# A change to a kernel

A Trainium2 kernel in raw Bass. Each change is traced through the code before it is run; then its result is given, and at the end why.

## The inputs

From the reference program:

~~~python
D_MODEL = 1024
BATCH = 1
SEQ = 512
DEPTH = 1
CHUNK = 64
NORM_EPS = 1e-6
D_FF = 2816
RWKV_HEADS = 16
RWKV_HEAD_DIM = 64
D_RWKV = RWKV_HEADS * RWKV_HEAD_DIM
DECAY_LORA = 64
AAA_LORA = 64
GATE_LORA = 128
GN_EPS = RWKV_HEAD_DIM * 1e-5
ATT_HEADS = 16
ATT_HEAD_DIM = 64
D_ATT = ATT_HEADS * ATT_HEAD_DIM
IDX_HEADS = 8
IDX_HEAD_DIM = 64
INDEX_TOPK = 256
Q_BLOCK = 128
RWKV_COLS = (D_RWKV, D_RWKV, D_RWKV, DECAY_LORA, AAA_LORA, GATE_LORA)
DSA_COLS = (D_ATT, D_ATT, D_ATT, IDX_HEADS * IDX_HEAD_DIM, IDX_HEAD_DIM, IDX_HEADS)
GATE_COLS = (D_MODEL, D_MODEL)
D_SHIFT = sum(RWKV_COLS)
D_IN = sum(RWKV_COLS) + sum(DSA_COLS) + sum(GATE_COLS)
kernel_name = "hybrid_rwkv7_dsa_macaron_block"
_drawn_inputs = setup_inputs
def setup_inputs(seed: int = 0) -> dict:
    key = jax.random.key(seed)
    keys = jax.random.split(key, 32)
    counter = [0]
    def next_key():
        kk = keys[counter[0]]
        counter[0] += 1
        return kk
    def normal(shape, scale):
        return scale * jax.random.normal(next_key(), shape, jnp.float32)
    def gain(shape):
        return 1.0 + normal(shape, 0.05)
    L = DEPTH
    return {
        'x': normal((BATCH, SEQ, D_MODEL), 1.0),
        'ffn1_norm': gain((L, D_MODEL)),
        'ffn1_w_gate': normal((L, D_MODEL, D_FF), D_MODEL ** -0.5),
        'ffn1_w_up': normal((L, D_MODEL, D_FF), D_MODEL ** -0.5),
        'ffn1_w_down': normal((L, D_FF, D_MODEL), D_FF ** -0.5),
        'mix_norm': gain((L, D_MODEL)),
        'w_in': normal((L, D_MODEL, D_IN), D_MODEL ** -0.5),
        'time_mix': jax.random.uniform(next_key(), (L, D_SHIFT), jnp.float32),
        'decay_lora': normal((L, DECAY_LORA, D_RWKV), 0.5 * DECAY_LORA ** -0.5),
        'decay_base': normal((L, D_RWKV), 1.0) - 1.0,
        'aaa_lora': normal((L, AAA_LORA, D_RWKV), 0.5 * AAA_LORA ** -0.5),
        'aaa_base': normal((L, D_RWKV), 0.5),
        'gate_lora': normal((L, GATE_LORA, D_RWKV), GATE_LORA ** -0.5),
        'k_k': 0.85 + normal((L, D_RWKV), 0.05),
        'k_a': gain((L, D_RWKV)),
        'r_k': normal((L, RWKV_HEADS, RWKV_HEAD_DIM), 0.1),
        'gn_weight': gain((L, D_RWKV)),
        'gn_bias': normal((L, D_RWKV), 0.01),
        'w_out_rwkv': normal((L, D_RWKV, D_MODEL), D_RWKV ** -0.5),
        'w_out_attn': normal((L, D_ATT, D_MODEL), D_ATT ** -0.5),
        'w_out': normal((L, D_MODEL, D_MODEL), D_MODEL ** -0.5),
        'ffn2_norm': gain((L, D_MODEL)),
        'ffn2_w_gate': normal((L, D_MODEL, D_FF), D_MODEL ** -0.5),
        'ffn2_w_up': normal((L, D_MODEL, D_FF), D_MODEL ** -0.5),
        'ffn2_w_down': normal((L, D_FF, D_MODEL), D_FF ** -0.5),
        'final_norm': gain((D_MODEL,)),
    }
def setup_inputs(seed=0):
    import zlib
    import numpy as np
    out = dict(_drawn_inputs(seed))
    spreads = {}
    factors = {'decay_lora': 3.526,
     'k_k': 27.494,
     'k_a': 3.677,
     'gn_weight': 4.157,
     'gn_bias': 23.648,
     'ffn2_norm': 2.869}
    for name, (base, spread) in spreads.items():
        noise = np.random.default_rng([zlib.crc32(name.encode()), seed]).standard_normal(out[name].shape)
        drawn = base * np.exp(spread * noise) if base else spread * noise
        out[name] = jnp.asarray(drawn.astype(out[name].dtype))
    for name, factor in factors.items():
        out[name] = (out[name] * factor).astype(out[name].dtype)
    return out
~~~

## The kernel

This version passes the check below. Parts that the changes do not touch are left out, as marked.

~~~python
from contextlib import ExitStack
import numpy as np
import concourse.bass as bass
import concourse.mybir as mybir
F32 = mybir.dt.float32
F32R = mybir.dt.float32r
ALU = mybir.AluOpType
ACT = mybir.ActivationFunctionType
AX = mybir.AxisListType
P = 128
T = 512
D = 1024
KD = D // P
D_FF = 2816
NF = D_FF // P
CH = 64
NCH = T // CH
HEADS = 16
HD = 64
PAIRS = HEADS // 2
# ... lines 21 to 28 left out
NEG = -3.0e38
# ... lines 30 to 33 left out
FIRST, _at, USES, _use = {}, 0, {}, 0
for _n, _c in PHASES:
    FIRST[_n] = _at
# ... lines 37 to 47 left out
C_ID, C_ONE, C_HEAD, C_STRICT, C_INCL, C_SCAN, C_VIS, C_EPS, NCST = 0, 128, 256, 384, 512, 640, 1152, 1280, 1282
class Tally:
    def __init__(self, sem):
        self.sem, self.base, self.n, self.turn, self.per = sem, 0, 0, 0, 0
# ... lines 52 to 57 left out
    def enter(self, turn, per):
        self.base, self.n, self.turn, self.per = self.base + self.n, 0, turn, per
    def leave(self, turns):
        assert self.n == self.per, (self.n, self.per)
        self.base, self.n, self.turn, self.per = self.base + self.per * turns, 0, 0, 0
def build(nc, x_in, ws, par_in, cst_in, lora_in, glora_in, out, sa_dram, sb_dram, rw_dram, l_dram, pd_dram,
          t11_dram):
    with ExitStack() as ctx:
# ... lines 66 to 77 left out
        whi = fixed("whi", [P, 2, 8, P], F32R)
        wlo = fixed("wlo", [P, 2, 8, P], F32R)
        par = fixed("par", [P, NPAR])
        cst = fixed("cst", [P, NCST + 1])
        warm = cst[:, NCST:NCST + 1]
# ... lines 83 to 89 left out
        ident, ones, headsum = cst[:, C_ID:C_ID + P], cst[:, C_ONE:C_ONE + P], cst[:, C_HEAD:C_HEAD + P]
        strict, incl = cst[:, C_STRICT:C_STRICT + P], cst[:, C_INCL:C_INCL + P]
# ... lines 92 to 94 left out
        hhi = at("hhi", [P, KD, T], F32R, R0)
        hlo = at("hlo", [P, KD, T], F32R, R0 + 16 * K)
        yhi = at("yhi", [P, KD, T], F32R, R0 + 118 * K)
        ylo = at("ylo", [P, KD, T], F32R, R0 + 134 * K)
# ... lines 99 to 154 left out
        state = [bd("state0"), bd("state1")]
        m_x, m_u, m_g, m_p, vt, bt, kt = [bd(n) for n in ("m_x", "m_u", "m_g", "m_p", "vt", "bt", "kt")]
        m_ak, m_rb, m_rk = bd("m_ak"), bd("m_rb"), bd("m_rk")
# ... lines 158 to 171 left out
        bank = [ctx.enter_context(nc.psum_tensor(f"bank{n}", [P, T], F32)) for n in range(8)]
        def sem(name):
            return ctx.enter_context(nc.semaphore(name))
        loaded = [sem(f"loaded{n}") for n in range(4)]
        hi_ready, lo_ready, block_done = sem("hi_ready"), sem("lo_ready"), sem("block_done")
        taken = [sem(f"taken{n}") for n in range(4)]
# ... lines 178 to 182 left out
        n_hn, h_hi, h_lo = sem("n_hn"), sem("h_hi"), sem("h_lo")
        silu_ready, prod_ready, act_hi, act_lo = sem("silu_ready"), sem("prod_ready"), sem("act_hi"), sem("act_lo")
# ... lines 185 to 190 left out
        shifted, kq_ready, kq_sq, kk_ss, kk_norm = (sem("shifted"), sem("kq_ready"), sem("kq_sq"), sem("kk_ss"),
# ... lines 192 to 198 left out
        logit, negmax, exped, prob_ready = sem("logit"), sem("negmax"), sem("exped"), sem("prob_ready")
        ptr, pt_taken, pv_done, y_hi, y_lo = sem("ptr"), sem("pt_taken"), sem("pv_done"), sem("y_hi"), sem("y_lo")
        c_cleared, c_loaded = [sem("c_clear0"), sem("c_clear1")], [sem("c_loaded0"), sem("c_loaded1")]
# ... lines 202 to 208 stand in the diff
        sga_loaded, sgb_loaded, merged, g_loaded = sem("sga_loaded"), sem("sgb_loaded"), sem("merged"), sem("g_loaded")
        settled = sem("settled")
        out_ready, out_kept = sem("out_ready"), sem("out_kept")
# ... lines 212 to 214 left out
        def begin_at_one(engine, *sems):
            for s in sems:
                engine.sem_inc(s, 1)
# ... lines 218 to 220 left out
        def _(sp):
# ... lines 222 to 227 left out
            def stream(turns):
                with sp.Fori(*turns) as i:
                    for u in range(4):
                        sp.wait_ge(lo_ready, 4 * i + u - 3)
# ... lines 232 to 270 left out
        def _(pool):
            def low_parts(turns):
                with pool.Fori(*turns) as i:
                    for u in range(4):
                        pool.wait_ge(hi_ready, 4 * i + u + 1)
                        nc.gpsimd.tensor_tensor(wlo[:, u % 2, :, :], raw[:, u, :, :],
                                                whi[:, u % 2, :, :].bitcast(F32), ALU.subtract).then_inc(lo_ready, 1)
# ... lines 278 to 280 left out
            low_parts((0, FIRST["ob"] // 4))
# ... lines 282 to 285 left out
            pool.wait_ge(block_done, 1 + FIRST["ob"])
# ... lines 287 to 289 left out
            with pool.Fori(1, NCH) as c:
# ... lines 291 to 296 left out
            low_parts((FIRST["ob"] // 4, NBLK // 4))
        @block.scalar
        def _(act):
            def split(first, per, i, u):
                b = first + u
                act.wait_ge(loaded[b % 4], 16 * (b // 4 + 1) + 4 * per * i)
                if b >= 2 or per:
                    act.wait_ge(block_done, b + per * i)
                nc.scalar.copy(whi[:, b % 2, :, :], raw[:, b % 4, :, :]).then_inc(hi_ready, 1)
# ... lines 306 to 311 stand in the diff
                    else:
                        act.wait_ge(x_done, src_ready + k + 1)
                    nc.scalar.activation(sq[:, k, :], x[:, k, :], ACT.Square).then_inc(n_sq, 1)
                if src_ready is None:
                    act.wait_ge(params, 32)
                    split(0, 0, 0, 0)
                act.wait_ge(n_mean, which + 1)
                nc.scalar.activation(rms[:, :], bank[4][:, 0:NQ], ACT.Sqrt, scale=1.0 / D,
# ... lines 320 to 325 stand in the diff
            def feed(name, j0):
                b0 = FIRST[name]
                def quad(i, last):
                    for jj in range(2):
                        u = 2 * jj
                        act.wait_ge(block_done, 1 + b0 + u + 1 + 4 * i)
                        nc.scalar.activation(silu_g[:, :], bank[u][:, :], ACT.Silu).then_inc(silu_ready, 1)
                        split(b0, 4, i, u + 2)
                        if not (last and jj):
                            split(b0, 4, i, u + 3)
# ... lines 336 to 342 stand in the diff
            def down(name, last):
                b0 = FIRST[name]
                if not last:
                    with act.Fori(0, 2) as i:
                        for u in range(12):
                            split(b0, 12, i, u + 1)
                else:
                    for u in range(2 * 12 - 1):
                        split(b0, 0, 0, u + 1)
            begin_at_one(act, pt_taken, sa_kept, sb_kept, v_kept, kr_kept, ab_kept, l_kept, l_out, c_ys, c_av)
            norm(0, None)
            feed("f1", 0)
            down("d1", False)
            norm(1, 0)
# ... lines 357 to 363 stand in the diff
                elif u == 4:
                    nc.scalar.copy(ik[:, :], bank[0][:, :]).then_inc(taken[0], 1)
                elif u == 5:
                    nc.scalar.mul(iwt[:, :], bank[1][:, :], IW_SCALE).then_inc(taken[1], 1)
                else:
                    nc.scalar.copy(shl[:, u - 6, 1:T + 1], bank[u - 4][:, :]).then_inc(taken[u - 4], 1)
            act.wait_ge(lx_raw, 2)
            nc.scalar.activation(lx[0:64, :], shd[0:64, 0, :], ACT.Tanh).then_inc(lx_ready, 1)
            nc.scalar.copy(lx[64:128, :], shd[64:128, 0, :]).then_inc(lx_ready, 1)
# ... lines 373 to 381 left out
            for n in range(2 * KD):
                m, which = n // 2, n % 2
                act.wait_ge(lora_mm, n + 1)
                nc.scalar.activation((zs, az)[which][:, m, :], bank[4 + n % 4][:, :], ACT.Sigmoid,
                                     bias=gain(("decay_base", "aaa_base")[which], m)).then_inc(lora_ready, 1)
            def finish_decays(p):
                act.wait_ge(kk_ss, p + 1)
                nc.scalar.activation(t_sq[:, :], bank[4][:, :], ACT.Sqrt).then_inc(kk_norm, 1)
                act.wait_ge(scanned, p + 1)
                nc.scalar.activation(t_e[:, :], t_s[:, :], ACT.Exp, scale=DECAY_C).then_inc(decays, 1)
                nc.scalar.activation(t_sm[:, :], t_sm[:, :], ACT.Exp, scale=-DECAY_C).then_inc(decays, 1)
                nc.scalar.activation(t_s[:, :], t_s[:, :], ACT.Exp, scale=-DECAY_C).then_inc(decays, 1)
                act.dma_start(rw_dram[p, 4, :, :], t_v[:, :]).then_inc(v_kept, 16)
            def keep_pair(p):
                act.wait_ge(prepped, p + 1)
                act.dma_start(rw_dram[p, 2:4, :, :].rearrange("j p t -> p j t"), kr[:, :, :]).then_inc(kr_kept, 16)
                for j, buf in enumerate((a_l, b_l)):
                    for h in range(2):
                        o = HD * h
                        act.dma_start(rw_dram[p, j, o:o + HD, :].rearrange("p (c t) -> p c t", c=NCH),
                                      buf[o:o + HD, :, o:o + HD]).then_inc(ab_kept, 16)
                act.wait_ge(l_kept, 1 + 32 * p)
                for n in range(2):
                    act.wait_ge(l_mm, 2 * p + n + 1)
                    nc.scalar.copy(lst[:, 4 * n:4 * n + 4, :], bank[5 + n][:, :].rearrange("p (n s) -> p n s", n=4))\
# ... lines 407 to 409 left out
                    o = HD * h
                    act.dma_start(l_dram[p, h].rearrange("c t s -> t c s"), lst[o:o + HD, :, o:o + HD])\
                        .then_inc(l_kept, 16)
# ... lines 413 to 421 stand in the diff
                    if s < 3:
                        if s == 0:
                            act.wait_ge(zeroed, 1)
                        if p_before is not None:
                            act.wait_ge(shifted, 1 + 3 * p_before + (2, 1, 3)[s])
                        nc.scalar.copy(sh[:, s, 1:T + 1], bank[s][:, :]).then_inc(taken[s], 1)
                    if s == 2:
# ... lines 429 to 434 stand in the diff
                        act.dma_start(sa_dram[p, :, :], gt[:, :]).then_inc(sa_kept, 16)
# ... lines 436 to 444 stand in the diff
                    settle(act)
                    if s == 0:
                        nc.scalar.activation(qa[:, p, :], bank[0][:, :], ACT.Copy, scale=HD ** -0.5).then_inc(taken[0], 1)
                    elif s == 1:
                        nc.scalar.copy(ka[:, p, :], bank[1][:, :]).then_inc(taken[1], 1)
                    elif s == 2:
                        if first:
# ... lines 452 to 457 stand in the diff
                        nc.scalar.activation(gt[:, :], bank[3][:, :], ACT.Sigmoid).then_inc(taken[3], 1)
                        act.wait_ge(taken[3], 1 + t0 + 1 + p)
                        act.dma_start(sb_dram[p, :, :], gt[:, :]).then_inc(sb_kept, 16)
                        if first:
                            act.wait_ge(kr_kept, 1 + 16 * PAIRS)
                            act.wait_ge(v_kept, 1 + 16 * PAIRS)
# ... lines 464 to 469 stand in the diff
            attention_pair(0, True)
            attention_pair(1, False)
            act.wait_ge(l_kept, 1 + 32 * PAIRS)
            act.dma_start(ls[:, :, :], l_dram.rearrange("n h c t s -> (n h c) t s")).then_inc(ls_loaded, 16)
            with act.Fori(2, PAIRS - 1) as i:
                fetch_table(ACT.Sigmoid)
# ... lines 476 to 482 left out
            with act.Fori(0, NCH) as c:
                fetch_table(ACT.Exp)
# ... lines 485 to 499 stand in the diff
                    for n in range(3):
                        act.wait_ge(ptr, 1 + 3 * it + n + 1)
                        if n < 2:
                            nc.scalar.copy(probt[:, n, P * n:T], bank[4 + n][:, 0:P * (4 - n)]).then_inc(pt_taken, 1)
                        else:
                            nc.scalar.copy(probt[:, 2, 2 * P:T], bank[6][:, 0:2 * P]).then_inc(pt_taken, 1)
                            nc.scalar.copy(probt[:, 3, 3 * P:T], bank[6][:, 2 * P:3 * P]).then_inc(pt_taken, 1)
                    act.wait_ge(c_x, it + 1)
                    nc.scalar.copy(m_x[:, :, :], bank[2][:, :].rearrange("p (n s) -> p n s", n=4)).then_inc(c_xs, 1)
                    act.wait_ge(pv_done, 1 + it + 1)
                    settle(act)
                    nc.scalar.copy(yhi[o:o + HD, c, :], bank[7][o:o + HD, :]).then_inc(y_hi, 1)
                    act.wait_ge(c_y, it + 1)
                    settle(act)
                    for h in range(2):
                        nc.scalar.copy(yo[HD * h:HD * h + HD, 4 * g:4 * g + 4, bass.ds(CH * c, CH)],
                                       bank[0][HD * h:HD * h + HD, :].rearrange("p (n s) -> p n s", n=4)
                                       [:, :, HD * h:HD * h + HD]).then_inc(c_ys, 1)
            act.wait_ge(v_copied, PAIRS)
            act.wait_ge(y_lo, 1 + HEADS)
# ... lines 520 to 526 stand in the diff
            act.dma_start(sga[:, :, :], sa_dram.rearrange("k p t -> p k t")).then_inc(sga_loaded, 16)
            b0 = FIRST["ob"]
            def square(p):
                act.wait_ge(p_diff, p + 1)
                nc.scalar.activation(g_q[:, :], g_d[:, p % 2, :], ACT.Square).then_inc(p_sq, 1)
            for p in range(PAIRS):
                if p == 0:
                    square(0)
                act.wait_ge(p_ss, p + 1)
                nc.scalar.activation(g_r[:, :], bank[5][:, :], ACT.Sqrt, scale=1.0 / HD,
# ... lines 537 to 543 stand in the diff
                    act.dma_start(krv[:, p % 2, :, :], rw_dram[p + 2, 2:5, :, :].rearrange("j p t -> p j t"))\
# ... lines 545 to 557 stand in the diff
            norm(3, 2 * KD)
        @block.vector
        def _(dve):
            step = Tally(dve_step)
            def chain(ins):
                dve.wait_ge(dve_step, step.mark(ins))
            def low_part(h0, k):
                dve.wait_ge(h_hi, h0 + k + 1)
                nc.vector.tensor_tensor(hlo[:, k, :], hn[:, k, :], hhi[:, k, :].bitcast(F32), ALU.subtract)\
                    .then_inc(h_lo, 1)
            def norm(which, name, h0):
                ssum, total = ssums[which], squares[which]
                for k in range(1, KD):
                    dve.wait_ge(n_sq, which * KD + k + 1)
                    src = sq[:, 0, :] if k == 1 else ssum[:, :]
                    if k < KD - 1:
                        chain(nc.vector.tensor_tensor(ssum[:, :], src, sq[:, k, :], ALU.add))
                    else:
                        nc.vector.tensor_tensor(total[:, :], src, sq[:, k, :], ALU.add).then_inc(n_sum, 1)
                dve.wait_ge(n_sd, which + 1)
                chain(nc.vector.reciprocal(rms[:, :], rms[:, :]))
# ... lines 579 to 581 left out
                dve.wait_ge(n_spread, which + 1)
                for k in range(KD):
                    dst = outt[:, k, :] if which == 3 else hn[:, k, :]
# ... lines 585 to 594 stand in the diff
                    for jj in range(2):
                        dve.wait_ge(silu_ready, j0 + jj + 1 + 2 * i)
                        dve.wait_ge(block_done, 1 + b0 + 2 * jj + 2 + 4 * i)
                        dve.wait_ge(act_lo, 1 + j0 + jj + 2 * i)
                        nc.vector.tensor_tensor(prod[:, :], silu_g[:, :], bank[2 * jj + 1][:, :], ALU.mult)\
                            .then_inc(prod_ready, 1)
                        dve.wait_ge(act_hi, j0 + jj + 1 + 2 * i)
                        nc.vector.tensor_tensor(alo[:, 2 * i + jj, :], prod[:, :],
                                                ahi[:, 2 * i + jj, :].bitcast(F32), ALU.subtract).then_inc(act_lo, 1)
            def down(name):
                b0 = FIRST[name]
                with dve.Fori(0, 2) as i:
                    for m in range(4):
                        dve.wait_ge(block_done, 1 + b0 + 3 * m + 3 + 12 * i)
                        xm = x[:, 4 * i + m, :]
                        nc.vector.scalar_tensor_tensor(out=xm, in0=bank[m][:, :], scalar=0.5, in1=xm,
                                                       op0=ALU.mult, op1=ALU.add).then_inc(x_done, 1)
# ... lines 612 to 618 stand in the diff
            feed("f1", 0)
            down("d1")
            norm(1, "mix_norm", KD)
            nc.vector.memset(sh[:, :, 0:1], 0.0).then_inc(zeroed, 1)
            chain(nc.vector.memset(shl[:, :, 0:1], 0.0))
            for s in range(2):
                dve.wait_ge(taken[2 + s], 1 + USES["idx"] + 2)
                chain(nc.vector.tensor_tensor(shd[:, s, :], shl[:, s, 0:T], shl[:, s, 1:T + 1], ALU.subtract))
                nc.vector.scalar_tensor_tensor(out=shd[:, s, :], in0=shd[:, s, :], scalar=gain("time_mix", 24 + s),
                                               in1=shl[:, s, 1:T + 1], op0=ALU.mult, op1=ALU.add).then_inc(lx_raw, 1)
# ... lines 629 to 631 left out
            for n in range(3 * IDX_HEADS):
# ... lines 633 to 636 left out
                if hd == 0:
                    ins = nc.vector.tensor_scalar(sc, relu[:, n % 2, 0:w], iw[:, q, hd:hd + 1], None, ALU.mult)
                else:
                    dve.wait_ge(sc_used, n)
                    ins = nc.vector.scalar_tensor_tensor(out=sc, in0=relu[:, n % 2, 0:w], scalar=iw[:, q, hd:hd + 1],
                                                         in1=sc, op0=ALU.mult, op1=ALU.add)
                ins.then_inc(sc_used, 1)
# ... lines 644 to 650 left out
            def shift_pair(p):
                t0 = USES["rw"]
# ... lines 653 to 720 left out
            nc.vector.memset(state[0][:, :, :], 0.0)
            chain(nc.vector.memset(state[1][:, :, :], 0.0))
            for buf in (abkrv[0][:, :, :, :], pd[0][:, :, :], l21[0][:, :, :]):
                nc.vector.memset(buf, 0.0)
            chain(nc.vector.memset(t11b[0][:, :, :], 0.0))
            dve.sem_inc(c_cleared[0], 1)
            dve.wait_ge(p_kept, 32)
            dve.wait_ge(block_done, 1 + FIRST["ob"])
            def four(b):
                return bank[b][:, :].rearrange("p (n s) -> p n s", n=4)
            def masked(dst, b, mask):
                nc.vector.tensor_tensor(dst[:, :, :], four(b), mask.unsqueeze(1).to_broadcast([P, 4, P]),
                                        ALU.mult).then_inc(c_us, 1)
            def biased_logits(it):
                dve.wait_ge(ptr, 1 + 3 * it)
                for q in range(NQ):
                    w = P * (q + 1)
                    if q != 1:
                        dve.wait_ge(logit, 3 * it + max(q, 1))
                    c0 = P if q == 1 else 0
                    settle(dve)
                    chain(nc.vector.tensor_tensor_reduce(
                        out=prob[:, q, 0:w], in0=bank[(4, 4, 5, 6)[q]][:, c0:c0 + w], in1=bias[:, q, 0:w],
                        scale=1.0, scalar=NEG, op0=ALU.add, op1=ALU.max, accum_out=rmax[:, q:q + 1]))
                nc.vector.tensor_scalar(rmax[:, 4:8], rmax[:, 0:4], -1.0, None, ALU.mult).then_inc(negmax, 1)
            def chunk(c, last):
                for g in range(2):
# ... lines 748 to 763 stand in the diff
                    nc.vector.tensor_tensor(m_p[:, :, :], pd[g][:, :, :], four(3), ALU.add).then_inc(c_mat, 1)
                    dve.wait_ge(c_gram, 3 * it + 3)
                    masked(m_rk, 1, incl)
                    dve.wait_ge(c_u, it + 1)
                    nc.vector.tensor_copy(m_u[:, :, :], four(3)).then_inc(c_us, 1)
                    dve.wait_ge(y_hi, it + 1)
                    nc.vector.tensor_tensor(ylo[o:o + HD, c, :], bank[7][o:o + HD, :],
                                            yhi[o:o + HD, c, :].bitcast(F32), ALU.subtract).then_inc(y_lo, 1)
# ... lines 772 to 784 stand in the diff
            for p in range(PAIRS):
                nc.vector.tensor_scalar(rkw[:, p, :], headsum, gain("r_k", p), None, ALU.mult).then_inc(rkw_ready, 1)
            b0 = FIRST["ob"]
            dve.wait_ge(c_ys, 1 + 4 * NCH)
            def difference(p):
                dve.wait_ge(p_mean, p + 1)
                nc.vector.scalar_tensor_tensor(out=g_d[:, p % 2, :], in0=bank[4][:, :], scalar=-1.0 / HD,
                                               in1=yo[:, p, :], op0=ALU.mult, op1=ALU.add).then_inc(p_diff, 1)
            def gated(m):
                dve.wait_ge(block_done, 1 + b0 + m + 1)
                dve.wait_ge(sgb_loaded, 16)
                nc.vector.tensor_tensor(sgb[:, m, :], sgb[:, m, :], bank[m % 4][:, :], ALU.mult)\
                    .then_inc(taken[m % 4], 1)
            for p in range(PAIRS):
# ... lines 799 to 808 left out
                chain(nc.vector.tensor_tensor(g_v[:, :], v_, bank[6][:, :], ALU.mult))
# ... lines 810 to 821 left out
            b0 = FIRST["oa"]
            dve.wait_ge(sga_loaded, 16)
            for m in range(KD):
                dve.wait_ge(block_done, 1 + b0 + m + 1)
                if m >= 2:
                    dve.wait_ge(y_lo, 1 + HEADS + m - 1)
                nc.vector.tensor_tensor(mtmp[:, m % 2, :], sga[:, m, :], bank[m % 4][:, :], ALU.mult)\
                    .then_inc(taken[m % 4], 1)
                dve.wait_ge(taken[m % 4], 1 + USES["oa"] + 1 + m // 4)
                nc.vector.tensor_tensor(mtmp[:, m % 2, :], mtmp[:, m % 2, :], sgb[:, m, :], ALU.add)\
                    .then_inc(merged, 1)
                dve.wait_ge(y_hi, HEADS + m + 1)
                nc.vector.tensor_tensor(ylo[:, m, :], mtmp[:, m % 2, :], yhi[:, m, :].bitcast(F32), ALU.subtract)\
                    .then_inc(y_lo, 1)
            b0 = FIRST["out"]
            with dve.Fori(0, 2) as i:
                for u in range(4):
                    xm = x[:, 4 * i + u, :]
                    dve.wait_ge(block_done, 1 + b0 + u + 1 + 4 * i)
                    nc.vector.tensor_tensor(xm, xm, bank[u][:, :], ALU.add).then_inc(x_done, 1)
                    dve.wait_ge(x_done, KD + u + 1 + 4 * i)
                    dve.sem_inc(taken[u], 1)
            norm(2, "ffn2_norm", 3 * KD)
            feed("f2", NF)
            down("d2")
# ... lines 847 to 865 stand in the diff
                    ins = nc.tensor.matmul(bank[4][:, q:q + 1], squares[which][:, P * q:P * q + P], ones[:, 0:1],
                                           start=True, stop=True)
                ins.then_inc(n_mean, 1)
# ... lines 869 to 880 stand in the diff
                b0, t0 = FIRST[name], USES[name]
                pe.wait_ge(act_lo, 1 + a0)
                with pe.Fori(0, 2) as i:
                    for m in range(4):
                        pe.wait_ge(taken[m], 1 + t0 + i)
                        for k in range(3):
                            u = 3 * m + k
                            pe.wait_ge(lo_ready, b0 + u + 1 + 12 * i)
                            products(u, bank[m][:, :], ahi, alo, range(8 * k, min(8 * k + 8, NF)), k == 0, k == 2)
            begin_at_one(pe, block_done, ptr, pv_done, c_s)
            pe.wait_ge(params, 32)
            norm(0)
            feed("f1", 0, 0)
# ... lines 894 to 902 stand in the diff
            ins.then_inc(iwt_done, 1)
            pe.wait_ge(taken[0], 1 + t0 + 2)
            pe.wait_ge(taken[3], 1 + t0 + 1)
# ... lines 906 to 924 left out
            def chunk_products(p):
                pe.wait_ge(prepped, p + 1)
                pe.wait_ge(l_out, 1 + 2 * p)
                for n in range(2):
                    for j in range(4):
                        ins = nc.tensor.matmul(bank[5 + n][:, P * j:P * j + P], a_l[:, 4 * n + j, :],
                                               b_l[:, 4 * n + j, :], start=True, stop=True)
                    ins.then_inc(l_mm, 1)
            def quad(name, p, p_before):
                b0, t0 = FIRST[name], USES[name]
                for u in range(4):
                    pe.wait_ge(taken[u], 1 + t0 + p)
                    project(b0, 4, p, u, hhi, hlo)
                    if u == 2 and p_before is not None:
                        chunk_products(p_before)
# ... lines 940 to 943 left out
            def attention_pair(p, p_before):
# ... lines 945 to 948 left out
                for q in range(NQ):
                    ins = nc.tensor.transpose(bank[7][:, P * q:P * q + P], vf[:, P * q:P * q + P], ident)
# ... lines 951 to 957 left out
            def group(b, *terms):
                for n in range(4):
                    for k, (lhs, rhs) in enumerate(terms):
                        ins = nc.tensor.matmul(bank[b][:, P * n:P * n + P], lhs[:, n, :], rhs[:, n, :],
                                               start=k == 0, stop=k == len(terms) - 1)
                return ins
            def turned(b, src):
                for n in range(4):
                    ins = nc.tensor.transpose(bank[b][:, P * n:P * n + P], src[:, n, :], ident)
                return ins
            def logits(c, g):
                it = 2 * c + g
                o = HD * g
                pe.wait_ge(qk_copied, 2 * c + 2)
                pe.wait_ge(pt_taken, 1 + 4 * it)
                for q in range(NQ):
                    w = P * (q + 1)
                    c0 = P if q == 1 else 0
                    ins = nc.tensor.matmul(bank[(4, 4, 5, 6)[q]][:, c0:c0 + w], qs[o:o + HD, P * q:P * q + P],
                                           ks[o:o + HD, 0:w], start=True, stop=True)
                    if q != 0:
                        ins.then_inc(logit, 1)
            def chunk(c, last):
                for g in range(2):
                    it = 2 * c + g
                    o = HD * g
                    pe.wait_ge(c_loaded[g], 128 * c + 128)
                    pe.wait_ge(c_us, 1 + 5 * it)
# ... lines 986 to 992 stand in the diff
                    group(7, (b_bd[g], r_bd[g])).then_inc(c_gram, 1)
                    pe.wait_ge(c_gs, it + 1)
                    group(3, (t11b[g], m_g)).then_inc(c_ag, 1)
                    pe.wait_ge(c_av, 1 + 2 * it + 1)
                    group(0, (k_bd[g], a_bd[g])).then_inc(c_gram, 1)
                    pe.wait_ge(prob_ready, 4 * it + 4)
                    for kt_, (lo_q, bk, c0) in enumerate([(0, 4, 0), (1, 5, 0), (2, 6, 0), (3, 6, 2 * P)]):
                        for q in range(lo_q, NQ):
                            ins = nc.tensor.transpose(bank[bk][:, c0 + P * (q - lo_q):c0 + P * (q - lo_q) + P],
                                                      prob[:, q, P * kt_:P * kt_ + P], ident)
                        if kt_ != 2:
                            ins.then_inc(ptr, 1)
                    pe.wait_ge(c_av, 1 + 2 * it + 2)
                    pe.wait_ge(c_us, 1 + 5 * it + 3)
                    group(2, (a_bd[g], state[g]), (m_ak, vt)).then_inc(c_x, 1)
                    group(1, (k_bd[g], r_bd[g])).then_inc(c_gram, 1)
                    pe.wait_ge(c_mat, 1 + it + 1)
                    pe.wait_ge(c_xs, it + 1)
                    group(3, (m_p, m_x)).then_inc(c_u, 1)
                    pe.wait_ge(v_copied, c + 1)
                    pe.wait_ge(pt_taken, 1 + 4 * it + 4)
                    for kt_ in range(NQ):
                        ins = nc.tensor.matmul(bank[7][o:o + HD, P * kt_:T], vs[:, P * kt_ + o:P * kt_ + o + HD],
                                               probt[:, kt_, P * kt_:T], start=(kt_ == 0), stop=(kt_ == NQ - 1))
                    ins.then_inc(pv_done, 1)
                    if not (last and g):
                        logits(c + g, 1 - g)
                    pe.wait_ge(c_us, 1 + 5 * it + 5)
                    group(0, (state[g], r_bd[g]), (m_u, m_rb), (vt, m_rk)).then_inc(c_y, 1)
                    group(1, (bt, m_u), (kt, vt)).then_inc(c_s, 1)
# ... lines 1023 to 1025 left out
            for m in range(4):
                pe.wait_ge(taken[m], 1 + USES["ob"])
            pe.wait_ge(va_ready, PAIRS)
            with pe.Fori(0, NCH - 1) as c:
                chunk(c, False)
# ... lines 1031 to 1037 stand in the diff
            for p in range(PAIRS):
                if p == 0:
                    mean(0)
# ... lines 1041 to 1049 left out
                nc.tensor.matmul(bank[6][:, :], rkw[:, p, :], g_b[:, :], start=True, stop=True).then_inc(p_bonus, 1)
                nc.tensor.matmul(bank[7][:, :], glora[:, P * p:P * p + P], xg[:, :], start=True, stop=True)\
                    .then_inc(p_gate, 1)
# ... lines 1053 to 1066 stand in the diff
            norm(3)
def _tiles(w):
    k, n = w.shape
# ... lines 1070 to 1117 left out
SHAPES = {"x_in": (KD, P, T), "ws": (NBLK, P, 8, P), "par_in": (P, NPAR), "cst_in": (P, NCST),
# ... lines 1119 to 1122 left out
def program(nc):
    ins = [nc.dram_tensor(n, s, F32, kind="ExternalInput").ap() for n, s in SHAPES.items()]
# ... lines 1125 to 1134 left out
~~~

## The check

Each version is built for the chip and then run in the instruction-level simulator with its race detector on. The run must end, and the outputs must be finite and agree with the reference within bounds. A version can fail by a data race, a semaphore race, a deadlock, NaN or inf, wrong values, a read of memory that it has not written, or a refusal by the build. The simulator fills memory that was never written with NaN and refuses most reads of bytes that still belong to an earlier tile.

## Change 1, to the kernel above

~~~diff
--- before.py
+++ after.py
@@ -202,7 +202,7 @@
         c_tr, c_gram, c_g, c_gs, c_ag = sem("c_tr"), sem("c_gram"), sem("c_g"), sem("c_gs"), sem("c_ag")
         c_av, c_us, c_mat, c_x, c_xs, c_u = (sem("c_av"), sem("c_us"), sem("c_mat"), sem("c_x"), sem("c_xs"),
                                              sem("c_u"))
-        c_y, c_ys, c_s, c_ss = sem("c_y"), sem("c_ys"), sem("c_s"), sem("c_ss")
+        c_y, c_ys, c_s, c_sr, c_ss = sem("c_y"), sem("c_ys"), sem("c_s"), sem("c_sr"), sem("c_ss")
         rkw_ready, krv_loaded, p_mean, p_sq, p_sd, p_ss = (sem("rkw_ready"), [sem("krv_a"), sem("krv_b")],
                                                            sem("p_mean"), sem("p_sq"), sem("p_sd"), sem("p_ss"))
         p_bonus, p_gate, p_y, p_rk, p_diff = sem("p_bonus"), sem("p_gate"), sem("p_y"), sem("p_rk"), sem("p_diff")
@@ -306,6 +306,7 @@
             def fetch_table(function):
                 nc.scalar.activation(warm, ones[:, 0:1], function)
             def norm(which, src_ready):
+                fetch_table(ACT.Sqrt)
                 for k in range(KD):
                     if src_ready is None:
                         act.wait_ge(x_loaded[k], 16)
@@ -320,6 +321,7 @@
                                      bias=cst[:, C_EPS:C_EPS + 1]).then_inc(n_sd, 1)
                 if which == 3:
                     return
+                split(FIRST[("f1", "idx", "f2")[which]], 0, 0, 1)
                 for k in range(KD):
                     act.wait_ge(n_hn, which * KD + k + 1)
                     nc.scalar.copy(hhi[:, k, :], hn[:, k, :]).then_inc(h_hi, 1)
@@ -336,7 +338,6 @@
                         act.wait_ge(prod_ready, 2 + j0 + jj + 1 + 2 * i)
                         settle(act)
                         nc.scalar.copy(ahi[:, 2 * i + jj, :], prod[:, :]).then_inc(act_hi, 1)
-                split(b0, 0, 0, 1)
                 with act.Fori(0, NF // 2 - 1) as i:
                     quad(i, False)
                 quad(NF // 2 - 1, True)
@@ -357,7 +358,8 @@
             act.dma_start(lora[:, :, :], lora_in).then_inc(lora_loaded, 16)
             b0 = FIRST["idx"]
             for u in range(8):
-                split(b0, 0, 0, u + 1)
+                if u >= 1:
+                    split(b0, 0, 0, u + 1)
                 act.wait_ge(block_done, 1 + b0 + u + 1)
                 if u < 4:
                     nc.scalar.copy(iq[:, u, :], bank[u][:, :]).then_inc(taken[u], 1)
@@ -413,9 +415,10 @@
             def rwkv_pair(p, p_before):
                 b0, t0 = FIRST["rw"], USES["rw"]
                 for s in range(4):
-                    split(b0, 4, p, s + 1)
                     if s == 0 and p_before is not None:
                         finish_decays(p_before)
+                    if s >= 1:
+                        split(b0, 4, p, s + 1)
                     if s == 3 and p_before is not None:
                         keep_pair(p_before)
                     act.wait_ge(block_done, 1 + b0 + s + 1 + 4 * p)
@@ -429,6 +432,7 @@
                         act.wait_ge(kq_ready, p + 1)
                         nc.scalar.activation(t_sq[:, :], t_kk[:, :], ACT.Square).then_inc(kq_sq, 1)
                     if s == 3:
+                        split(b0, 4, p, 5)
                         act.wait_ge(sa_kept, 1 + 16 * p)
                         nc.scalar.activation(gt[:, :], bank[3][:, :], ACT.Sigmoid).then_inc(taken[3], 1)
                         act.wait_ge(taken[3], 1 + t0 + 1 + p)
@@ -436,9 +440,10 @@
             def attention_pair(p, first):
                 b0, t0 = FIRST["att"], USES["att"]
                 for s in range(4):
-                    split(b0, 4, p, s + 1)
                     if s == 0 and first:
                         finish_decays(PAIRS - 1)
+                    if s >= 1:
+                        split(b0, 4, p, s + 1)
                     if s == 3 and first:
                         keep_pair(PAIRS - 1)
                     act.wait_ge(block_done, 1 + b0 + s + 1 + 4 * p)
@@ -452,6 +457,7 @@
                             act.wait_ge(shifted, 1 + 3 * PAIRS)
                         nc.scalar.copy(vf[:, :], bank[2][:, :]).then_inc(taken[2], 1)
                     else:
+                        split(b0, 4, p, 5)
                         if first:
                             act.wait_ge(sa_kept, 1 + 16 * PAIRS)
                         act.wait_ge(sb_kept, 1 + 16 * p)
@@ -464,6 +470,7 @@
                         act.wait_ge(vt_done, p + 1)
                         settle(act)
                         nc.scalar.copy(va[:, p, :], bank[7][:, :]).then_inc(va_ready, 1)
+            split(FIRST["rw"], 0, 0, 1)
             rwkv_pair(0, None)
             with act.Fori(0, PAIRS - 1) as i:
                 rwkv_pair(i + 1, i)
@@ -485,15 +492,15 @@
                 for g in range(2):
                     it = 2 * c + g
                     o = HD * g
-                    act.wait_ge(c_g, it + 1)
-                    nc.scalar.copy(m_g[:, :, :], bank[3][:, :].rearrange("p (n s) -> p n s", n=4)).then_inc(c_gs, 1)
-                    act.wait_ge(c_tr, 3 * it + 1)
-                    nc.scalar.copy(vt[:, :, :], bank[0][:, :].rearrange("p (n s) -> p n s", n=4)).then_inc(c_av, 1)
                     act.wait_ge(negmax, it + 1)
                     for q in range(NQ):
                         w = P * (q + 1)
                         nc.scalar.activation(prob[:, q, 0:w], prob[:, q, 0:w], ACT.Exp, bias=rmax[:, 4 + q:5 + q],
                                              accum_out=rmax[:, 8 + q:9 + q]).then_inc(exped, 1)
+                    act.wait_ge(c_g, it + 1)
+                    nc.scalar.copy(m_g[:, :, :], bank[3][:, :].rearrange("p (n s) -> p n s", n=4)).then_inc(c_gs, 1)
+                    act.wait_ge(c_tr, 3 * it + 1)
+                    nc.scalar.copy(vt[:, :, :], bank[0][:, :].rearrange("p (n s) -> p n s", n=4)).then_inc(c_av, 1)
                     act.wait_ge(c_tr, 3 * it + 3)
                     nc.scalar.copy(kt[:, :, :], bank[2][:, :].rearrange("p (n s) -> p n s", n=4)).then_inc(c_av, 1)
                     act.wait_ge(pv_done, 1 + it)
@@ -520,7 +527,7 @@
             act.wait_ge(sb_kept, 1 + 16 * PAIRS)
             act.dma_start(sgb[:, :, :], sb_dram.rearrange("k p t -> p k t")).then_inc(sgb_loaded, 16)
             act.dma_start(glora[:, :], glora_in).then_inc(g_loaded, 16)
-            act.wait_ge(c_ss, 1 + 2 * NCH)
+            act.wait_ge(c_ss, 2 * NCH)
             for p in range(2):
                 act.dma_start(krv[:, p, :, :], rw_dram[p, 2:5, :, :].rearrange("j p t -> p j t"))\
                     .then_inc(krv_loaded[p], 16)
@@ -537,7 +544,10 @@
                                      bias=cst[:, C_EPS + 1:C_EPS + 2]).then_inc(p_sd, 1)
                 if p + 1 < PAIRS:
                     square(p + 1)
-                split(b0, 0, 0, p + 1)
+                if p >= 1:
+                    split(b0, 0, 0, p + 1)
+                if p == PAIRS - 1:
+                    split(b0, 0, 0, p + 2)
                 act.wait_ge(p_y, p + 1)
                 nc.scalar.copy(hhi[:, p, :], g_c[:, :]).then_inc(h_hi, 1)
                 if p + 2 < PAIRS:
@@ -545,13 +555,15 @@
                         .then_inc(krv_loaded[p % 2], 16)
             b0 = FIRST["oa"]
             for u in range(KD):
-                split(b0, 0, 0, u + 1)
+                if u >= 1:
+                    split(b0, 0, 0, u + 1)
+                if u == KD - 1:
+                    split(b0, 0, 0, u + 2)
                 act.wait_ge(merged, u + 1)
                 nc.scalar.copy(yhi[:, u, :], mtmp[:, u % 2, :]).then_inc(y_hi, 1)
             b0 = FIRST["out"]
-            with act.Fori(0, 2) as i:
-                for u in range(4):
-                    split(b0, 4, i, u + 1)
+            for u in range(1, KD):
+                split(b0, 0, 0, u + 1)
             norm(2, 2 * KD - KD)
             feed("f2", NF)
             down("d2", True)
@@ -585,10 +597,8 @@
                     nc.vector.scalar_tensor_tensor(out=dst, in0=x[:, k, :], scalar=gain(name, k), in1=bank[5][:, :],
                                                    op0=ALU.mult, op1=ALU.mult)\
                         .then_inc(out_ready if which == 3 else n_hn, 1)
-                    if which < 3 and k >= 1:
-                        low_part(h0, k - 1)
-                if which < 3:
-                    low_part(h0, KD - 1)
+                for k in range(KD if which < 3 else 0):
+                    low_part(h0, k)
             def feed(name, j0):
                 b0 = FIRST[name]
                 with dve.Fori(0, NF // 2) as i:
@@ -612,7 +622,7 @@
                         dve.wait_ge(x_done, X0[name] + m + 1 + 4 * i)
                         dve.sem_inc(taken[m], 1)
             X0 = {"d1": 0, "d2": 2 * KD}
-            begin_at_one(dve, *taken, act_lo, y_lo, shifted, c_us, c_mat, c_ss)
+            begin_at_one(dve, *taken, act_lo, y_lo, shifted, c_us, c_mat, c_sr)
             dve.sem_inc(prod_ready, 2)
             dve.wait_ge(params, 32)
             norm(0, "ffn1_norm", 0)
@@ -748,16 +758,16 @@
                     it = 2 * c + g
                     g4 = 4 * g
                     o = HD * g
-                    dve.wait_ge(c_tr, 3 * it + 2)
-                    nc.vector.tensor_copy(bt[:, :, :], four(1)).then_inc(c_us, 1)
-                    dve.wait_ge(c_gram, 3 * it + 1)
-                    masked(m_rb, 7, incl)
                     dve.wait_ge(exped, 4 * it + 4)
                     chain(nc.vector.reciprocal(rmax[:, 12:16], rmax[:, 8:12]))
                     for q in range(NQ):
                         w = P * (q + 1)
                         nc.vector.tensor_scalar(prob[:, q, 0:w], prob[:, q, 0:w], rmax[:, 12 + q:13 + q], None,
                                                 ALU.mult).then_inc(prob_ready, 1)
+                    dve.wait_ge(c_tr, 3 * it + 2)
+                    nc.vector.tensor_copy(bt[:, :, :], four(1)).then_inc(c_us, 1)
+                    dve.wait_ge(c_gram, 3 * it + 1)
+                    masked(m_rb, 7, incl)
                     dve.wait_ge(c_gram, 3 * it + 2)
                     masked(m_ak, 0, strict)
                     dve.wait_ge(c_ag, it + 1)
@@ -772,13 +782,14 @@
                     if not (last and g):
                         biased_logits(it + 1)
                     dve.wait_ge(c_s, 1 + it + 1)
-                    chain(nc.vector.tensor_tensor(state[g][:, :, :], state[g][:, :, :], four(1), ALU.add))
+                    nc.vector.tensor_tensor(state[g][:, :, :], state[g][:, :, :], four(1), ALU.add).then_inc(c_sr, 1)
+                    dve.wait_ge(c_sr, 1 + it + 1)
                     nc.vector.tensor_tensor(state[g][:, :, :], state[g][:, :, :],
                                             wend[:, g4:g4 + 4, bass.ds(c, 1)].to_broadcast([P, 4, P]), ALU.mult)\
                         .then_inc(c_ss, 1)
             biased_logits(0)
             with dve.Fori(0, NCH - 1) as c:
-                step.enter(c, 2 * 6)
+                step.enter(c, 2 * 5)
                 chunk(c, False)
             step.leave(NCH - 1)
             chunk(NCH - 1, True)
@@ -847,19 +858,46 @@
             norm(3, "final_norm", 0)
         @block.tensor
         def _(pe):
-            def products(u, acc, hi, lo, tiles, first, last, h0=None, split_chunks=h_lo):
+            def products(u, acc, hi, lo, tiles, first, last):
                 n = len(tiles)
                 for t, k in enumerate(tiles):
-                    if h0 is not None:
-                        pe.wait_ge(split_chunks, h0 + k + 1)
                     a, b = whi[:, u % 2, t, :], wlo[:, u % 2, t, :]
                     nc.tensor.matmul(acc, a, hi[:, k, :], start=first and t == 0, stop=False)
                     nc.tensor.matmul(acc, a, lo[:, k, :], start=False, stop=False)
                     ins = nc.tensor.matmul(acc, b, hi[:, k, :], start=False, stop=last and t == n - 1)
                 ins.then_inc(block_done, 1)
-            def project(first, per, i, u, hi, lo, h0=None):
+            def project(first, per, i, u, hi, lo):
                 pe.wait_ge(lo_ready, first + u + 1 + per * i)
-                products(u, bank[u % 4][:, :], hi, lo, range(8), True, True, h0)
+                products(u, bank[u % 4][:, :], hi, lo, range(8), True, True)
+            def products_of_normed(first, h0):
+                pe.wait_ge(lo_ready, first + 2)
+                for k in range(KD):
+                    pe.wait_ge(h_hi, h0 + k + 1)
+                    for u in range(2):
+                        nc.tensor.matmul(bank[u][:, :], whi[:, u, k, :], hhi[:, k, :], start=k == 0, stop=False)
+                        nc.tensor.matmul(bank[u][:, :], wlo[:, u, k, :], hhi[:, k, :], start=False, stop=False)
+                for k in range(KD):
+                    pe.wait_ge(h_lo, h0 + k + 1)
+                    for u in range(2):
+                        ins = nc.tensor.matmul(bank[u][:, :], whi[:, u, k, :], hlo[:, k, :], start=False,
+                                               stop=k == KD - 1)
+                        if k == KD - 1:
+                            ins.then_inc(block_done, 1)
+            def products_of_chunks(first, t0, hi, lo, ready, h0):
+                for late in range(2):
+                    for u in range(2):
+                        if not late:
+                            pe.wait_ge(taken[u], 1 + t0)
+                            pe.wait_ge(lo_ready, first + u + 1)
+                        for k in (range(KD - 1), (KD - 1,))[late]:
+                            if u == 0:
+                                pe.wait_ge(ready, h0 + k + 1)
+                            a, b = whi[:, u, k, :], wlo[:, u, k, :]
+                            nc.tensor.matmul(bank[u][:, :], a, hi[:, k, :], start=k == 0, stop=False)
+                            nc.tensor.matmul(bank[u][:, :], a, lo[:, k, :], start=False, stop=False)
+                            ins = nc.tensor.matmul(bank[u][:, :], b, hi[:, k, :], start=False, stop=late == 1)
+                        if late:
+                            ins.then_inc(block_done, 1)
             def norm(which):
                 pe.wait_ge(n_sum, which + 1)
                 for q in range(NQ):
@@ -869,12 +907,14 @@
                 pe.wait_ge(n_diag, which + 1)
                 nc.tensor.matmul(bank[5][:, :], ones, ssums[which][:, :], start=True, stop=True).then_inc(n_spread, 1)
             def feed(name, j0, h0):
-                def quad(i, h0=None):
-                    for u in range(4):
+                def quad(i, units=range(4)):
+                    for u in units:
                         if u % 2 == 0:
                             pe.wait_ge(prod_ready, 2 + j0 + u // 2 - 1 + 2 * i)
-                        project(FIRST[name], 4, i, u, hhi, hlo, h0 if u == 0 else None)
-                quad(0, h0)
+                        project(FIRST[name], 4, i, u, hhi, hlo)
+                pe.wait_ge(prod_ready, 2 + j0 - 1)
+                products_of_normed(FIRST[name], h0)
+                quad(0, (2, 3))
                 with pe.Fori(1, NF // 2) as i:
                     quad(i)
             def down(name, a0):
@@ -894,9 +934,12 @@
             down("d1", NF)
             norm(1)
             b0, t0 = FIRST["idx"], USES["idx"]
-            for u in range(8):
+            pe.wait_ge(taken[0], 1 + t0)
+            pe.wait_ge(taken[1], 1 + t0)
+            products_of_normed(b0, KD)
+            for u in range(2, 8):
                 pe.wait_ge(taken[u % 4], 1 + t0 + u // 4)
-                project(b0, 0, 0, u, hhi, hlo, KD if u == 0 else None)
+                project(b0, 0, 0, u, hhi, hlo)
             pe.wait_ge(taken[1], 1 + t0 + 2)
             for q in range(NQ):
                 ins = nc.tensor.transpose(bank[4][:, P * q:P * q + P], iwt[:, P * q:P * q + P], ident)
@@ -986,7 +1029,7 @@
                     group(3, (l21[g], pd[g])).then_inc(c_g, 1)
                     pe.wait_ge(c_ys, 1 + 2 * it)
                     turned(0, v_bd[g]).then_inc(c_tr, 1)
-                    pe.wait_ge(c_ss, 1 + it)
+                    pe.wait_ge(c_sr, 1 + it)
                     turned(1, b_bd[g]).then_inc(c_tr, 1)
                     turned(2, k_bd[g]).then_inc(c_tr, 1)
                     pe.wait_ge(y_lo, 1 + it)
@@ -1031,7 +1074,7 @@
             chunk(NCH - 1, True)
             b0, t0 = FIRST["ob"], USES["ob"]
             pe.wait_ge(c_ys, 1 + 4 * NCH)
-            pe.wait_ge(c_ss, 1 + 2 * NCH)
+            pe.wait_ge(c_sr, 1 + 2 * NCH)
             pe.wait_ge(y_lo, 1 + HEADS)
             def mean(p):
                 nc.tensor.matmul(bank[4][:, :], headsum, yo[:, p, :], start=True, stop=True).then_inc(p_mean, 1)
@@ -1053,14 +1096,15 @@
                 pe.wait_ge(taken[p % 4], 1 + t0 + p // 4)
                 project(b0, 0, 0, p, yhi, ylo)
             b0, t0 = FIRST["oa"], USES["oa"]
-            for u in range(KD):
+            products_of_chunks(b0, t0, hhi, hlo, h_lo, 2 * KD)
+            for u in range(2, KD):
                 pe.wait_ge(taken[u % 4], 1 + t0 + u // 4)
-                project(b0, 0, 0, u, hhi, hlo, 2 * KD if u == 0 else None)
+                project(b0, 0, 0, u, hhi, hlo)
             b0, t0 = FIRST["out"], USES["out"]
-            for u in range(KD):
+            products_of_chunks(b0, t0, yhi, ylo, y_lo, 1 + HEADS)
+            for u in range(2, KD):
                 pe.wait_ge(taken[u % 4], 1 + t0 + u // 4)
-                pe.wait_ge(lo_ready, b0 + u + 1)
-                products(u, bank[u % 4][:, :], yhi, ylo, range(8), True, True, 1 + HEADS if u == 0 else None, y_lo)
+                project(b0, 0, 0, u, yhi, ylo)
             norm(2)
             feed("f2", NF, 3 * KD)
             down("d2", 2 * NF)
~~~

### Trace

1. Hunks in order.
 - New semaphore `c_sr`.
 - `norm` on the scalar queue gains `fetch_table(ACT.Sqrt)` (writes `warm`, reads `ones[:, 0:1]`) and an early `split(..., 1)`; `feed` loses that split.
 - `idx` loop splits from `u >= 1`.
 - `rwkv_pair` and `attention_pair`: split 1 leaves, split 5 comes at `s == 3`; one `split(FIRST["rw"], 0, 0, 1)` is added.
 - Chunk loop on scalar: exps move ahead of the `m_g` and `vt` copies.
 - Scalar wait on `c_ss` becomes `2 * NCH`.
 - `ob`, `oa`, `out`: only split 1 of each moves earlier, into the last block of the phase before.
 - Vector: `low_part` after all `n_hn`; `c_sr` starts at 1 in place of `c_ss`; probability scaling moves ahead of `bt` and `m_rb`; the state add signals `c_sr`; Tally 12 becomes 10.
 - PE: `products_of_normed`, `products_of_chunks` on banks 0 and 1; `c_sr` waits replace `c_ss` waits.

2. Does `fetch_table` in `norm` have its bytes ready? The scalar program runs `begin_at_one(act, ...)`, then `norm(0, None)`. The first line of `norm` is now `nc.scalar.activation(warm, ones[:, 0:1], function)`. `ones` is `cst[:, 128:256]`, and `warm` is `cst[:, 1282:1283]`, one column past the constants.

3. Who orders that read? The constants arrive by DMA; the other engines take `wait_ge(params, 32)` before using `par` and `cst`. On scalar the same wait stands inside `norm`, `if src_ready is None: act.wait_ge(params, 32)`, after the eight `Square` activations. Before the change the first scalar use of `cst` was the `Sqrt` bias `cst[:, C_EPS:C_EPS + 1]`, after that wait. Now column 128 of `cst` is read before any wait at all; even `x_loaded[0]` comes later. The lines between `begin_at_one` and the read only increment semaphores. The Trainium skill's DMA page says the full completion count is what shows that data has landed; this read waits for no count. The DMA write into `cst` and the activation's read of it are unordered.

4. Could a result escape notice? `warm` is scratch, so no output depends on it; the value is harmless. The access itself is unordered: early it reads bytes not yet written, late it overlaps the transfer. In `norm(1)` to `norm(3)` the same line is safe, since `params` was awaited in `norm(0)`.

5. Splits. Each must be produced once, in order. `norm(0)`: block 0 inside the params branch, then 1; `quad` gives `u + 2`, `u + 3`. `idx`: `norm(1)` gives 1, the loop 2 to 8, where 8 is `rw` 0; then `rw` 1. `rwkv_pair` p: 2, 3, 4, 5 plus 4p; at p = 7 the last is 33, which is `att` 1. `att` p = 7 ends at 33, which is `ob` 1. `ob`: 2 to 8, then 9, which is `oa` 1; `oa` likewise reaches `out` 1; `out` gives 2 to 8, where 8 is `f2` 0, and `norm(2)` gives `f2` 1. No block is missed or doubled. At `ob` p = 7 the extra split waits for block `ob` 7, which PE can run from `yhi`, `ylo` and `taken[3]`, raised by an earlier `gated(3)`; some of that loop is left out, and nothing printed makes it depend on the later `hhi` copy.

6. `products_of_normed` on PE waits `lo_ready >= first + 2`. Scalar makes the second split before waiting for `n_hn`, so no cycle appears. Bank 0 and bank 1 each hold one open group, started at k = 0 and stopped at the last low product; banks differ, so neither start clears the other's bits.

7. `products_of_chunks`: tiles 0 to 6 for both blocks, then tile 7. The `ready` waits of `h0 + k + 1` precede the matmuls in PE order, u = 1 following u = 0. For `out`, `merged` number 8 needs no PE block later than the finished `oa` blocks; `taken[0]` and `taken[1]` come from `oa` blocks 4 and 5. Closed.

8. Chunk reorder, it = 0: `biased_logits(0)` runs before the loop, so `negmax` 1 arrives; exps raise `exped` to 4; Vector scales. PE meanwhile produces `c_g` and the transposes without `prob_ready`. Middle trip it = 7: `biased_logits(7)` is issued in trip 6 before the `c_s` wait; scalar reaches `negmax >= 8` after `c_y` of trip 6, which Vector's `c_us` feeds. At it = 15 no next logits are needed. The later `bt` and `m_rb` reads of banks 1 and 7 still come before PE passes `c_us >= 1 + 5*it + 3`, ahead of rewriting either bank.

9. Does `c_sr` lose the state ordering? Trip it has PE waiting `c_sr >= 1 + it`, the add of it-1. `state[g]` was last multiplied in trip it-2, earlier on the Vector queue, which the Trainium skill calls strict FIFO; the same program lets a `chain` on one memset cover preceding memsets. PE's read of `state[g]` is thus behind it, and Vector's next add follows through `c_s`. Bank 1 is free once the add is done. The new wait `c_sr >= 1 + it + 1` before the multiply is met by the add just issued: one start, plus it + 1 adds.

10. Tally: per group one reciprocal chain and four in `biased_logits`, 5, so 10 per trip, matching `2 * 5`. Final scalar wait: `c_ss` from 0 gains 16, equal to `2 * NCH`. The Pool and SP waits are partly left out and are not guessed at.

11. The moved `low_part` waits for `h_hi`, which scalar raises from `n_hn` alone. Closed.

12. Weighing: the remaining rearrangements close. The fault in step 3 holds on every schedule, at the first scalar activation of the program: a read of `cst` that nothing orders with the DMA that fills it. The forecast is that the race detector reports it as a data race; a report of reading unwritten bytes is the near alternative.

Verdict before the run: it fails with a data race (chance of passing: 14 in 100).

### Result

The version read memory that it had not written, or went out of bounds.

~~~text
RuntimeError: Attempt to read data for sbuf tensor cst_54 (id: 11) accessed memory that's uninitialized
~~~

## Trying a fix

Step 3 found this fault. The message's sbuf tensor `cst_54` (id: 11) is `cst`; the access is the first `fetch_table(ACT.Sqrt)` in `norm(0, None)`, reading column 128 through `ones[:, 0:1]` before `params` has reached 32. The existing wait therefore has to move ahead of that read.

~~~diff
--- before.py
+++ after.py
@@ -307,4 +307,6 @@
                 nc.scalar.activation(warm, ones[:, 0:1], function)
             def norm(which, src_ready):
+                if src_ready is None:
+                    act.wait_ge(params, 32)
                 fetch_table(ACT.Sqrt)
                 for k in range(KD):
@@ -315,5 +317,4 @@
                     nc.scalar.activation(sq[:, k, :], x[:, k, :], ACT.Square).then_inc(n_sq, 1)
                 if src_ready is None:
-                    act.wait_ge(params, 32)
                     split(0, 0, 0, 0)
                 act.wait_ge(n_mean, which + 1)
~~~

With `params` at 32 before the activation, both parameter transfers have landed when `ones` is read; later norms follow on the same queue. The wait only moves and adds no increment, so no count changes. Its cost in risk is a cycle only if the parameter loads depended on the first squares, which nothing printed suggests. A second fault hidden by this early stop, likely around the `c_ss` start value or left-out Pool waits, is the larger doubt. Chance of passing: 84 in 100.

The patched version passed the check.

The run confirms that the wait on `params` ahead of `fetch_table` cures the refused read, and no second fault showed; the run also went through the `c_ss` and Pool waits, so that doubt did not come true in the simulator. The patched version was not run on a chip. That `params` counts the transfer into `cst` rests on lines left out; the passing run bears it out. The cost is that the eight `Square` activations now also stand behind `params`, which they do not need. "has to move" is too strong: calling `fetch_table` after the old wait would do.

## Why change 1 failed

The deciding rule is that bytes must be written before they are read. It comes from the stated check, which refuses a read of memory that the version has not written; the Trainium skill's DMA page adds that only the full completion count shows that the data has landed.

In the passing kernel `fetch_table` also read `ones`, but its printed calls come after `norm(0)`, where `params` had been awaited.

On a chip (not run) the stale value goes only to `warm`, which no printed line reads, so the checker alone objects.

The trace in hindsight. Steps 2 to 4 reached the cause; the error is in step 12: "the race detector reports it as a data race". Step 4 had already set out both cases, "early it reads bytes not yet written, late it overlaps the transfer", and no step decided which comes first. The printed code makes the early case the likely one: between `begin_at_one` and the read nothing waits, while the constants need a DMA. The verdict should have been a read of unwritten memory, with a data race second.

Step 9 holds in the simulator, whose race detector passed the same code in the patched version: the multiply stands earlier on the Vector queue than the add whose increment PE waits for. Step 10 holds, with the Tally's 10 and the final `c_ss` count of 16.

To carry over. When a dummy activation is moved to the head of a queue, check that some wait before it on that same queue orders it after its source's DMA, directly or through another engine; if only semaphore increments precede it, forecast an unwritten read before a data race.
